# A change to a kernel

A Trainium2 kernel in raw Bass. Each change is traced through the code before it is run; then its result is given, and at the end why.

## The inputs

From the reference program:

~~~python
D_MODEL = 1024
BATCH = 1
SEQ = 256
DEPTH = 1
MIX_WIDTH = D_MODEL
POOL_WIDTH = MIX_WIDTH // 2
POOL_WINDOWS = (2, 4, 8, 16)
N_POOL_GROUPS = len(POOL_WINDOWS)
POOL_GROUP_DIM = POOL_WIDTH // N_POOL_GROUPS
ATTN_WIDTH = MIX_WIDTH - POOL_WIDTH
HEAD_DIM = 64
N_ATTN_HEADS = ATTN_WIDTH // HEAD_DIM
DILATED_BRANCHES = ((128, 1), (512, 4), (2048, 16))
ATTN_BLOCK = 128
IN_WIDTH = POOL_WIDTH + 3 * ATTN_WIDTH
N_REL_BUCKETS = 32
REL_MAX_EXACT = N_REL_BUCKETS // 2
REL_MAX_DISTANCE = 2048
N_EXPERTS = 32
TOP_K = 4
D_EXPERT = D_MODEL
SWIGLU_LIMIT = 7.0
SWIGLU_ALPHA = 1.702
MOE_BLOCK = 128
PLE_DIM = 256
NORM_EPS = 1e-6
NEG_INF = -1e30
DEPTH_2 = 2
N_A_LAYERS = DEPTH_2 // 2
N_B_LAYERS = DEPTH_2 - N_A_LAYERS
LRU_WIDTH = D_MODEL
LRU_HEADS = 8
LRU_BLOCK = LRU_WIDTH // LRU_HEADS
CONV_WIDTH = 4
LRU_C = 8.0
ATTN_HEADS = 16
ATTN_HEAD_DIM = 64
ATTN_WIDTH_2 = ATTN_HEADS * ATTN_HEAD_DIM
Q_BLOCK = 128
PEER_HEADS = 8
PEER_NKEYS = 128
PEER_TOPK = 16
PEER_QDIM = 256
def setup_inputs(seed=0):
    out = dict(first_inputs(seed))
    for name, value in second_inputs(seed + 1).items():
        if name != "x":
            out[name + "_2"] = value
    return out
def setup_inputs(seed=0):
    import zlib
    import numpy as np
    out = dict(_drawn_inputs(seed))
    spreads = {}
    factors = {'b_gate_up': 8.0,
     'b_down': 8.0,
     'g_ple': 6.614,
     'norm_mix_2': 5.139,
     'a_b_r_2': 8.0,
     'a_b_i_2': 8.0,
     'kv_norm_2': 14.609,
     'norm_ffn_2': 35.966,
     'norm_ple_2': 64.0,
     'final_norm_2': 8.045}
    for name, (base, spread) in spreads.items():
        noise = np.random.default_rng([zlib.crc32(name.encode()), seed]).standard_normal(out[name].shape)
        drawn = base * np.exp(spread * noise) if base else spread * noise
        out[name] = __import__('jax').numpy.asarray(drawn.astype(out[name].dtype))
    for name, factor in factors.items():
        out[name] = (out[name] * factor).astype(out[name].dtype)
    return out
~~~

## The kernel

This version passes the check below. Parts that the changes do not touch are left out, as marked.

~~~python
from contextlib import ExitStack
import numpy as np
import concourse.bass as bass
import concourse.mybir as mybir
F32 = mybir.dt.float32
F32R = mybir.dt.float32r
BF16 = mybir.dt.bfloat16
I32 = mybir.dt.int32
U32 = mybir.dt.uint32
ACT = mybir.ActivationFunctionType
ALU = mybir.AluOpType
AX_X = mybir.AxisListType.X
P = 128
T = 256
D = 1024
DT = D // P
TT = T // P
W = DT * T
BANK = 512
EPS = 1e-6
# ... lines 21 to 27 left out
EXPERTS, TOP_K = 32, 4
CAP = 64
# ... lines 30 to 38 left out
PH, PTOP, PKEYS = 8, 16, 128
ROWS, MORE_ROWS, MORE_AT = 8, 1, 168
ROW = 2 * D
UNITS = TT * PH
PICKS = UNITS * PTOP
SHARE = 2
SHARES = PTOP // SHARE
PHASES = 2 * TT
PHASE = PH * PTOP
TICKS = PHASE // SHARE
DIAGS = 8
SIDE = P // 2
LAST_MERGE = 56
BIG = 16 * ROW
ADD, PROJ, SQUARE, SCALE, TURN, GAIN, GATE, SIGMOID, GATED = 0, 0, 0, 1, 1, 2, 2, 6, 7
SQUARE2, SCALE2, TURN2, GAIN2 = 7, 8, 8, 9
KEY, VALUE, KEY_COPY, KEY_TURN, KEY_KEEP, VALUE_KEEP = 9, 13, 13, 14, 15, 17
QUERY, QUERY_COPY, QUERY_TURN, QUERY_KEEP = 17, 21, 21, 22
HEADS, GROUP, GROUPS = 22, 4, HEADS2 // 4
SOFT, LOGS, MASKED, SUMS, ARGUE, EXPS, CAUSAL, WEIGH, KEEP = 1, 2, 3, 3, 5, 5, 6, 6, 7
# ... lines 59 to 65 stand in the diff
MERGED_BEFORE = 8
SECOND_CHOICE = {0: 1, 1: 2, 3: 3}
THIRD_ASK, THIRD_COPY, THIRD_SCORE = (3, 4), 4, 5
ADD_NEXT, SQUARE_NEXT, SUM_NEXT, ROOT_NEXT, NORM_NEXT = 2, 3, 5, 6, 7
FIRST_NEXT, NEXT_CHUNKS, NEXT_COPY, ASK_HERE, ASK_NEXT = 8, 2, 12, 15, 23
# ... lines 71 to 78 left out
EARLY, RESIDENT = 16, 11
AHEAD = (EARLY, RESIDENT)
SCRATCH = 4096
C_IDENT, C_ONES, C_TRIU, C_NTRI, C_NONES, C_IOTA = (P * k for k in range(6))
# ... lines 83 to 105 left out
def plan():
    first, n = {}, 0
# ... lines 108 to 115 left out
        first[name] = n
        n += chunks
    return first
def ring_plan(first):
    begin, end = first["proj_0"], first["late"] + DT - 2
# ... lines 121 to 124 left out
def row_buffer(k):
    return k % ROWS if k < MORE_AT else (k - MORE_AT + ROWS) % (ROWS + MORE_ROWS)
ROW_COUNT = []
for _k in range(PHASES * PHASE):
    ROW_COUNT.append(sum(row_buffer(m) == row_buffer(_k) for m in range(_k + 1)))
def chosen(f, t):
    if f == 0:
        return [FIRST_CHOICES[t]] if t in FIRST_CHOICES else []
    now = [(PH * f + 2 + j // 4, j % 4) for j in range(24) if int(1.75 * j) == t]
    if f < PHASES - 1 and CHOOSE <= t < CHOOSE + 8:
        now.append((PH * (f + 1) + (t - CHOOSE) // 4, (t - CHOOSE) % 4))
# ... lines 136 to 141 stand in the diff
    def __init__(self, eng, sem):
        self.eng, self.sem, self.n, self.turns = eng, sem, 0, 0
    def mark(self, ins):
        ins.then_inc(self.sem, 1)
        self.n += 1
        return self.n
    def wait(self, n=None):
        self.eng.wait_ge(self.sem, self.turns + (self.n if n is None else n))
    def link(self, ins):
        self.mark(ins)
        self.wait()
    def enter(self, turn, per, begin=0):
# ... lines 154 to 157 left out
def program(nc, io, out):
    first = plan()
    slot, slot_loads, freed_by = ring_plan(first)
    with ExitStack() as ctx:
# ... lines 162 to 173 left out
        eps = sb("eps", [P, 2])
# ... lines 175 to 177 left out
        ps = ctx.enter_context(nc.psum_tensor("ps", [P, 8, BANK], F32))
        toeplitz = nc.dram_tensor("toeplitz", (HEADS1, P, SPAN), F32, kind="Internal").ap()
        bias_rows = nc.dram_tensor("bias_rows", (HEADS1, SPAN), F32, kind="Internal").ap()
        ident, ones = con[:, C_IDENT:C_IDENT + P], con[:, C_ONES:C_ONES + P]
        triu, ntri = con[:, C_TRIU:C_TRIU + P], con[:, C_NTRI:C_NTRI + P]
        nones, iota = con[:, C_NONES:C_NONES + P], con[:, C_IOTA:C_IOTA + P]
        def col(name, k=0):
            a, n = PARAMS[name]
            return par[:, a + k:a + k + 1]
        def tile(buf, c, n=T):
# ... lines 188 to 194 left out
        attn_loaded, bias_loaded = sem("attn_loaded"), sem("bias_loaded")
        x_ready, h_ready = sem("x_ready"), sem("h_ready")
        sq_ready, ss_done, rms_ready = sem("sq_ready"), sem("ss_done"), sem("rms_ready")
        eps_ready, p_loaded = sem("eps_ready"), sem("p_loaded")
# ... lines 199 to 212 left out
        S = {n: sem(n) for n in names}
# ... lines 214 to 216 left out
        kept_loaded = sem("kept_loaded")
        a_out_loaded, a_out_used = [sem(f"a_out_loaded{k}") for k in range(2)], sem("a_out_used")
        rows_loaded = [sem(f"rows_loaded{k}") for k in range(ROWS + MORE_ROWS)]
# ... lines 220 to 265 left out
        at = lambda a, n: big[:, CHAIN + a:CHAIN + a + n]
        xk, hd, hd2 = hT, xT[:, 0:D], xT[:, D:2 * D]
        k2, v2, q2 = at(0, 2 * D), at(2 * D, 2 * D), hd
        scr, gatebuf = at(4 * D, D), at(5 * D, D)
# ... lines 270 to 272 left out
        late = [at(k * D, D) for k in range(4)]
        g_arg, g_rest = (small[:, 3456 + SHARE * k:3456 + SHARE * (k + 1)] for k in range(2))
        ss, rt, rr = (small[:, 3400 + 16 * k:3416 + 16 * k] for k in range(3))
        PLE, LRU, FINAL, FFN = 0, 2, 4, 6
# ... lines 277 to 298 left out
        p_sum, p_rec, p_nmax = (small[:, 960 + k * UNITS:960 + (k + 1) * UNITS] for k in range(3))
        r_tok, r_neg = small[:, 1008:1009], small[:, 1009:1010]
        cv = small[:, 1024:1024 + PICKS]
        rows_at = small[:, 1280:1280 + PICKS].bitcast(U32)
        dots, acts, coef = (small[:, 1536 + k * PICKS:1536 + (k + 1) * PICKS] for k in range(3))
        diag_at = small[:, 2304:2304 + DIAGS * SIDE]
        fold = small[:, 2816:2816 + SIDE]
        def rows(n):
            b = row_buffer(n)
            if b < ROWS:
                return big[:, b * ROW:(b + 1) * ROW]
            return ring[:, CHAIN_RING:RING, :].rearrange("p k d -> p (k d)")
        def diagonal(n):
            return diag_at[:, n % DIAGS * SIDE:(n % DIAGS + 1) * SIDE]
        def sides_of_rows():
            return slice(0, SIDE), slice(SIDE, P)
        def merged(f):
            return MERGED_BEFORE + f + 1
        def tok_bank(f):
# ... lines 318 to 323 stand in the diff
            return (6, 4, 6, 6)[q]
        def update(q, i):
            return (0, 3, 6, 8)[q] + i
        def turn_no(q, i):
            return (0, 3, 6, 7)[q] + i
        def gains_before(q, i):
            return (0, 16, 32, 36)[q] + (0, 4, 12)[i]
        w_router = small[:, 3520:3520 + DT * EXPERTS]
        w_down_bias, w_first_proj = spare[0:EXPERTS, 0:D], [tile(spare, 1 + c, D) for c in range(2)]
# ... lines 333 to 344 left out
        def _(sync):
# ... lines 346 to 457 left out
                    sync.wait_ge(S["tile_done"], 1)
# ... lines 459 to 475 left out
            sync.wait_ge(w_used, first["proj_1"] + 2)
            sync.dma_start(pT[:, :], io["p2"][1]).then_inc(p_loaded, 16)
            sync.wait_ge(w_used, first["keys1_1"] + 1)
            for k in range(2 + DT):
                w = (io["ple_w_proj"] if k < 2 else io["ple_w_gate"])[1]
                c = k if k < 2 else k - 2
                if k < len(late):
                    sync.dma_start(late[k], w[c * P:(c + 1) * P, :]).then_inc(kept_loaded, 16)
                else:
                    load(first["late"] + k - len(late), w[c * P:(c + 1) * P, :])
# ... lines 486 to 492 stand in the diff
        @block.tensor
        def _(pe):
            def chunk(n):
                pe.wait_ge(w_loaded[slot[n]], 16 * slot_loads[n])
                return ring[:, slot[n], :]
# ... lines 498 to 590 left out
            def finish_bank(b):
                for c in range(5, DT):
                    pe.wait_ge(S["mix_ready"], 4 + (c - 4) + 1)
                    w = chunk(first["w_out"] + c)
                    for e in (2 * b, 2 * b + 1):
                        last = pe.matmul(half(0, e), w[:, e * P:(e + 1) * P], msrc(c), start=False, stop=(c == DT - 1),
                                         skip_group_check=True)
# ... lines 598 to 802 left out
                        last.then_inc(S["tile_done"], 1)
# ... lines 804 to 818 left out
                pe.wait_ge(S["sq_tile"], 2 * j + 2)
# ... lines 820 to 845 left out
            def out_tile(tt, cs):
                for c in cs:
                    pe.wait_ge(S["gated_ready"], tt * DT + c + 1)
                    pe.wait_ge(a_out_loaded[c // 6], (96, 32)[c // 6])
                    for e in range(DT):
                        last = pe.matmul(ps[:, OUT_TILE_BANK[tt] + e // 4, (e % 4) * P:(e % 4 + 1) * P], a_out[c][:, e * P:(e + 1) * P],
                                         tile(mT, c)[:, tt * P:(tt + 1) * P], start=(c == 0 and e % 4 == 0),
                                         stop=(c == DT - 1), skip_group_check=True)
                    if tt:
                        last.then_inc(a_out_used, 1)
                    elif c == DT - 1:
                        last.then_inc(S["tile_done"], 1)
            def second_branch(cs):
                if cs[0] == 0:
# ... lines 860 to 876 stand in the diff
                        w = ple_chunk(2 + c) if seg == "ple_" else chunk(first[f"{seg}{q}"] + c)
                        for z in range(2):
                            last = pe.matmul(ps[:, bank + z, :], src[:, blocks(c)], w[:, z * BANK:(z + 1) * BANK],
                                             start=(c == 0), stop=(c == DT - 1), skip_group_check=True)
                        last.then_inc(ple_used if seg == "ple_" else w_used, 1)
                def key_value(z, src, bank, cs):
                    for c in cs:
                        k = z * DT + c
                        if k < AHEAD[q]:
                            pe.wait_ge(kept_loaded, 16 * EARLY)
# ... lines 887 to 893 left out
                        last.then_inc(w_used if k >= AHEAD[q] else S["kept_used"], 1)
                def turned(src, bank):
                    for c in range(DT):
                        last = pe.transpose(ps[:, bank + c // 4, blocks(c % 4)], src[:, blocks(c)], ident)
                    return last
                def turn(i, bank):
                    pe.wait_ge(S["hs_ready"], turn_no(q, i) + 1)
                    turned(scr, bank).then_inc(S["h_turned"], 1)
                def gained(i, act_ops, dve_ops):
                    pe.wait_ge(S["hd_act"], gains_before(q, i) + act_ops)
                    pe.wait_ge(S["hd_dve"], gains_before(q, i) + dve_ops)
                def two(at_tick):
                    return range(2 * (t - at_tick), 2 * (t - at_tick) + 2) if at_tick <= t < at_tick + 4 else ()
                def project(tile_):
                    for c in range(2):
                        w = ple_chunk(c)
                        for z in range(2):
                            last = pe.matmul(ps[:, B + z, :], tile(pT, c)[:, blocks(tile_)], w[:, z * BANK:(z + 1) * BANK],
# ... lines 912 to 930 stand in the diff
                    pe.wait_ge(S["xk_ready"], update(q, 0) + 1)
                    pe.wait_ge(p_loaded, 16 * (5 + q // 2))
                    project(tt)
                if q == LAST - 1 and t == LAST_PROJ:
                    pe.wait_ge(S["xk_ready"], update(q, 1) + 1)
                    project(1)
                if t == TURN:
                    turn(0, A)
                if two(GATE):
                    if t == GATE:
# ... lines 941 to 963 left out
                for g in range(GROUPS):
# ... lines 965 to 978 left out
                    if t == HEADS + GROUP * g + SUMS:
# ... lines 980 to 982 left out
                        for b in range(2):
                            z = ps[:, bank + b, 0:2 * n * P].rearrange("p (i j t) -> p i j t", i=2, j=n)
                            two_heads = slice(2 * b, 2 * b + 2)
                            last = pe.matmul(z[:, :, tt, :], ntri, spm[:, two_heads, :], start=False, stop=True,
                                             skip_group_check=True)
                            if tt:
                                pe.matmul(z[:, :, 0, :], ntri, sp_all[:, two_heads, 0, :], start=False, stop=True,
                                          skip_group_check=True)
                                last = pe.matmul(z[:, :, 0, :], nones, spm[:, two_heads, :], start=False, stop=True,
                                                 skip_group_check=True)
# ... lines 993 to 1045 left out
            def residual(tt):
                pe.wait_ge(S["idx_ready"], PH)
                if tt:
                    pe.wait_ge(S["x_kept"], 2)
                for c in range(DT):
                    last = pe.transpose(ps[:, 4 + c // 4, (c % 4) * P:(c % 4 + 1) * P],
                                        tile(xT, c)[:, tt * P:(tt + 1) * P], ident)
                last.then_inc(S["h_turned"], 1)
# ... lines 1054 to 1059 stand in the diff
                            bank = out_bank(f) + (z if by_halves else r)
                            last = pe.matmul(ps[tokens_ if by_halves else at, bank, :], diagonal(k)[tokens_, :],
# ... lines 1062 to 1067 stand in the diff
                pe.matmul(ps[low, out_bank(f) + 1, :], ident[high, high], gatebuf[high, 0:BANK], start=True, stop=True,
                          skip_group_check=True)
                pe.matmul(ps[high, out_bank(f), :], ident[low, low], gatebuf[low, 0:BANK], start=True, stop=True,
                          skip_group_check=True).then_inc(S["tile_done"], 1)
            def first_queries(g, cs):
# ... lines 1073 to 1082 left out
                if cs[-1] == DT - 1:
                    last.then_inc(S["tile_done"], 1)
# ... lines 1085 to 1144 left out
            pe.wait_ge(S["x_kept"], 4)
            for f in range(1, PHASES):
                if f >= 2:
                    pe.wait_ge(S["scores_kept"], 4 + 4 * (f - 1))
                for t in range(TICKS):
                    if f == LAST and t == LAST_MERGE:
                        merge(f)
# ... lines 1152 to 1159 stand in the diff
            act.wait_ge(eps_ready, 2)
            for j in range(4):
                act.wait_ge(x_loaded[j], 16)
                act.activation(tile(mT, j, 512), tile(xT, j, 512), ACT.Square).then_inc(sq_ready, 1)
            act.wait_ge(ss_done, 1)
            act.activation(rs[:, 0:T], ps[:, 7, 0:T], ACT.Sqrt, scale=1.0 / D, bias=eps[:, 0:1]).then_inc(rms_ready, 1)
# ... lines 1166 to 1200 left out
            for tt in range(TT):
                act.wait_ge(S["htok_done"], tt + 1)
                for b in range(2):
                    act.activation(mT[:, tt * D + b * BANK:tt * D + (b + 1) * BANK], ps[:, 2 * tt + b, :], ACT.Copy,
                                   scale=r_col[:, tt:tt + 1]).then_inc(S["htok_ready"], 1)
            for tt in range(TT):
                act.wait_ge(S["neg_top"], tt + 1)
                act.activation(r_exp[:, tt * 4:tt * 4 + 4], r_max[:, tt * 8:tt * 8 + 4], ACT.Exp,
                               bias=r_nmax[:, tt:tt + 1], accum_out=r_sum[:, tt:tt + 1]).then_inc(S["gate_exp"], 1)
# ... lines 1210 to 1273 left out
                    act.activation(of_tile(buf, b, tt), of_tile(xT, b, tt), ACT.Square).then_inc(S["sq_tile"], 1)
            def tile_root(j):
                tt = j % TT
                bias = eps[:, 1:2] if LRU <= j < FINAL else eps[:, 0:1]
# ... lines 1278 to 1284 left out
                    act.wait_ge(S["tile_done"], 1)
# ... lines 1286 to 1305 left out
                    act.wait_ge(S["tile_done"], 3)
# ... lines 1307 to 1309 left out
            for tt in range(TT):
                here = slice(tt * P, (tt + 1) * P)
                for k, name in enumerate(("b_r", "b_i")):
                    act.wait_ge(S["gates_done"], 2 * tt + k + 1)
                    for h in range(DT):
                        act.activation(tile(lru[2 + k], h)[:, here], narrow(2 * k, h), ACT.Sigmoid,
                                       bias=col(name, h)).then_inc(S["ri_ready"], 1)
# ... lines 1317 to 1322 left out
                for b in range(2):
                    act.wait_ge(S["lru_e"], 2 * tt + b + 1)
                    act.activation(of_tile(lru[2], b, tt), of_tile(lru[5], b, tt), ACT.Sqrt).then_inc(S["lru_sqrt"], 1)
# ... lines 1326 to 1328 left out
            def chain(q, t):
                tt, A, B = q % TT, pair_a(q), pair_b(q)
# ... lines 1331 to 1334 left out
                halves = lambda buf, z: buf[:, z * BANK:(z + 1) * BANK]
                def square(i):
                    m = update(q, i)
                    act.wait_ge(S["xk_ready"], m + 1)
                    step.link(act.activation(scr, x, ACT.Square, accum_out=ss[:, m:m + 1]))
                    act.activation(rt[:, m:m + 1], ss[:, m:m + 1], ACT.Sqrt, scale=1.0 / D, bias=eps[:, 0:1])\
                        .then_inc(S["rms_kept"], 1)
                def gain(i, bank, *gains):
                    act.wait_ge(S["h_turned"], TT + turn_no(q, i) + 1)
                    for dst, name, at in gains:
# ... lines 1345 to 1368 stand in the diff
                        act.wait_ge(S["kept_used"], EARLY + RESIDENT + DT)
                    for z in range(2):
                        act.activation(halves(gatebuf, z), ps[:, A + z, :], ACT.Sigmoid).then_inc(S["gate_kept"], 1)
                if t == SQUARE2:
                    square(1)
                if q >= TT:
                    return
                if t == GAIN2:
                    gain(1, A, (hd, "kv_norm", 0), (hd2, "norm_mix", DT))
                if t == KEY_COPY:
                    act.wait_ge(S["kept_used"], EARLY * q + DT)
                    for z in range(2):
                        act.copy(halves(scr, z), ps[:, B + z, :]).then_inc(S["k_copied"], 1)
                if t == KEY_KEEP:
                    act.wait_ge(S["k_turned"], q + 1)
                    for z in range(2):
                        act.copy(halves(k2[:, tt * D:(tt + 1) * D], z), ps[:, B + z, :]).then_inc(S["k2_ready"], 1)
# ... lines 1386 to 1394 left out
                for g in reversed(range(GROUPS)):
# ... lines 1396 to 1403 left out
                    if t == HEADS + GROUP * g + LOGS:
                        a = a_buf[:, 0:cols]
                        step.wait()
                        act.activation(a, a, ACT.Ln, bias=1.0).then_inc(S["ln_ready"], 1)
# ... lines 1408 to 1410 left out
                    if t == HEADS + GROUP * g + KEEP:
                        act.wait_ge(S["o_done"], no + 1)
                        act.copy(gatebuf[:, 2 * g * P:2 * (g + 1) * P], ps[:, bank, 0:2 * P]).then_inc(S["o_ready"], 1)
                if t == SQUARE3:
                    square(2)
                if t == GAIN3:
                    gain(2, B, (hd, "norm_ffn", DT))
                for z in range(2):
                    if t == ASK_COPY[z]:
                        used_through(act, f"ask{z}_{q}", 8)
                        for b in range(2):
                            act.copy(halves(pq2[:, z * D:(z + 1) * D], b), ps[:, A + b, :]).then_inc(S["pq_ready"], 1)
                    if t == SCORE_KEEP[z]:
                        used_through(act, f"keys{z}_{q}", 1)
# ... lines 1425 to 1430 stand in the diff
                act.copy(gatebuf[low, 0:BANK], ps[low, out_bank(f) + 1, :]).then_inc(S["sums_kept"], 1)
            def queries(z, tt):
                if tt:
                    used_through(act, ("wqa", "wqb")[z], DT)
                else:
                    act.wait_ge(S["tile_done"], 8)
                if z:
                    act.wait_ge(S["scored"], 4 + tt)
                for b in range(2):
                    act.copy(tile(asked(z, tt), b, BANK), ps[:, ask_bank(z, tt) + b, :]).then_inc(S["pq_ready"], 1)
            def first_queries(gs):
                for g in gs:
                    es = QUERY_GROUPS[g]
                    act.wait_ge(S["tile_done"], 5 + g)
# ... lines 1445 to 1447 left out
            def keep(z):
                act.wait_ge(S["scored"], 4 + 2 * z)
                for b in range(2):
                    act.copy(tile(mT, 2 * z + b, BANK), ps[:, score_bank(z, 1) + b, :]).then_inc(S["scores_kept"], 1)
            def exps(n):
                act.wait_ge(S["cv_ready"], n + 1)
                u = n % UNITS
                e = cv[:, u * PTOP:(u + 1) * PTOP]
# ... lines 1456 to 1476 stand in the diff
            branch(1)
            first_queries([1])
            exps(0)
            for f in range(PHASES):
                for t in range(TICKS):
# ... lines 1482 to 1503 left out
                    if f == 0 and t in (6 * SHARES + 1, 7 * SHARES + 1):
                        tt = t // SHARES - 6
                        act.wait_ge(S["h_turned"], tt + 1)
                        for z in range(2):
                            act.copy(xk[:, tt * D + z * BANK:tt * D + (z + 1) * BANK], ps[:, 4 + z, :])\
                                .then_inc(S["x_kept"], 1)
                    if f == LAST and t == LAST_MERGE:
# ... lines 1511 to 1518 stand in the diff
            link, mark = step.link, step.mark
            def norm(k, gains, dsts=(hT,), sem_=h_ready):
                dve.wait_ge(rms_ready, k + 1)
                link(dve.reciprocal(rs[:, T:2 * T], rs[:, 0:T]))
                for dst, (name, at) in zip(dsts, gains):
                    for c in range(DT):
                        dve.scalar_tensor_tensor(tile(dst, c), tile(xT, c), col(name, at + c), rs[:, T:2 * T],
# ... lines 1526 to 1530 left out
            dve.memset(eps[:, 1:2], EPS * EPS).then_inc(eps_ready, 1)
            dve.memset(eps[:, 0:1], EPS).then_inc(eps_ready, 1)
            dve.wait_ge(par_loaded, 16)
            for c in range(DT):
                dve.wait_ge(x_loaded[c // 2], 16)
                dve.tensor_scalar(tile(hT, c), tile(xT, c), col("g_mix", c), None, ALU.mult).then_inc(S["u_ready"], 1)
            def sum_squares(j, to, src, at):
                dve.wait_ge(sq_ready, at + j + 1)
                ins = dve.tensor_tensor(to, to if j > 1 else tile(src, 0, 512), tile(src, j, 512), ALU.add)
# ... lines 1540 to 1771 left out
                dve.wait_ge(S["sq_tile"], 2 * j + 2)
# ... lines 1773 to 1787 left out
                dve.wait_ge(S["sq_tile"], 2 * (j if j < FINAL else j - 2) + 2)
# ... lines 1789 to 1848 left out
                    dve.wait_ge(S["tile_done"], 2)
# ... lines 1850 to 1899 left out
            def scanned(tt, b):
# ... lines 1901 to 1905 left out
                if tt:
                    begin, part = u[:, :, 0:1], corner_part[:, 0:4].unsqueeze(2)
# ... lines 1908 to 1930 left out
                    dve.wait_ge(S["tile_done"], 4)
# ... lines 1932 to 1973 left out
            def rows_of(n):
# ... lines 1975 to 1977 left out
                for which in range(2):
# ... lines 1979 to 1986 left out
                    link(dve.tensor_reduce(i12[:, which * PTOP:(which + 1) * PTOP], pk, AX_X, ALU.add))
# ... lines 1988 to 1990 left out
            def choose(n, piece):
                if piece < 2:
                    best_keys(n, piece)
                elif piece == 2:
                    best_pairs(n)
# ... lines 1996 to 2040 stand in the diff
                n = tt + 1
                x = xk[:, tt * D:(tt + 1) * D]
                halves = lambda buf, z: buf[:, z * BANK:(z + 1) * BANK]
                pair = lambda bank, cols: ps[:, bank:bank + 2, 0:cols // 2]
                sides = lambda buf, cols: buf[:, 0:cols].rearrange("p (b d) -> p b d", b=2)
                def add(bank):
                    for z in range(2):
                        ins = dve.tensor_tensor(halves(x, z), ps[:, bank + z, :], halves(x, z), ALU.add)
                    ins.then_inc(S["xk_ready"], 1)
                def rms(i):
                    m = update(q, i)
                    dve.wait_ge(S["rms_kept"], m + 1)
                    link(dve.reciprocal(rr[:, m:m + 1], rt[:, m:m + 1]))
                    return rr[:, m:m + 1]
                def scale(i):
                    dve.tensor_scalar(scr, x, rms(i), None, ALU.mult).then_inc(S["hs_ready"], 1)
                def gain(i, bank, *gains):
                    dve.wait_ge(S["h_turned"], TT + turn_no(q, i) + 1)
                    for dst, name, at in gains:
                        for c in range(4, DT):
                            dve.tensor_scalar(dst[:, c * P:(c + 1) * P], ps[:, bank + 1, (c - 4) * P:(c - 3) * P],
# ... lines 2062 to 2080 stand in the diff
                        link(dve.tensor_tensor(halves(gatebuf, z), ps[:, B + z, :], halves(gatebuf, z), ALU.mult))
                        ins = dve.tensor_tensor(halves(x, z), halves(gatebuf, z), halves(x, z), ALU.add)
                    ins.then_inc(S["xk_ready"], 1)
                if q >= TT:
                    if t == SCALE2:
                        r = rms(1)
                        dve.wait_ge(bias_loaded, 64)
                        for z in range(2):
                            dve.scalar_tensor_tensor(halves(scr, z), halves(x, z), r, halves(hd2, z),
                                                     op0=ALU.mult, op1=ALU.mult).then_inc(S["out_ready"], 1)
# ... lines 2091 to 2095 left out
                if t == VALUE_KEEP:
                    if q:
                        used_through(dve, f"kv{q}", 16 - RESIDENT)
                    else:
                        dve.wait_ge(S["kept_used"], EARLY)
# ... lines 2101 to 2127 left out
            def keep_sums(f):
                high = sides_of_rows()[1]
                dve.wait_ge(S["rows_used"], PHASE * f + (2 * LAST_MERGE if f == LAST else PHASE))
                dve.tensor_copy(gatebuf[high, 0:BANK], ps[high, out_bank(f), :]).then_inc(S["sums_kept"], 1)
# ... lines 2132 to 2138 left out
            for f in range(PHASES):
                for t in range(TICKS):
                    share(f, t)
                    if f == 0 and t in SECOND_CHOICE:
                        choose(1, SECOND_CHOICE[t])
                    if f == 0 and t == ADD_NEXT:
                        add_recurrent(1)
                    if f == 0 and t == SUM_NEXT:
                        sum_blocks(FFN + 1)
                    if f == 0 and t == NORM_NEXT:
                        tile_norm(FFN + 1, lambda c: col("norm_ffn", c))
                    if f == LAST and t == LAST_MERGE:
# ... lines 2151 to 2158 stand in the diff
            pool.dma_start(bias_rows, row).then_inc(S["toep_loaded"], 16)
            pool.wait_ge(S["toep_loaded"], 16)
            pool.dma_start(toeplitz, bias_rows.unsqueeze(1).broadcast_to((HEADS1, P, SPAN))).then_inc(S["toep_loaded"], 16)
            pool.wait_ge(S["toep_loaded"], 32)
            for h in range(HEADS1):
# ... lines 2164 to 2168 left out
            for n in range(2 * UNITS):
                pool.wait_ge(S["idx_ready"], n + 1)
                for k in range(n * PTOP, (n + 1) * PTOP):
                    if k >= MORE_AT + MORE_ROWS:
                        pool.wait_ge(S["rows_used"], k + 1 - ROWS - MORE_ROWS)
                    elif k >= MORE_AT:
                        pool.wait_ge(w_used, first["proj_0"])
                    elif k >= ROWS:
                        pool.wait_ge(S["rows_used"], k + 1 - ROWS)
# ... lines 2178 to 2185 left out
def kernel(**inputs):
# ... lines 2187 to 2192 left out
    def by_partition(w, blocks):
        e, rows, width = w.shape
# ... lines 2195 to 2243 left out
~~~

## The check

Each version is built for the chip and then run in the instruction-level simulator with its race detector on. The run must end, and the outputs must be finite and agree with the reference within bounds. A version can fail by a data race, a semaphore race, a deadlock, NaN or inf, wrong values, a read of memory that it has not written, or a refusal by the build. The simulator fills memory that was never written with NaN and refuses most reads of bytes that still belong to an earlier tile.

## Change 1, to the kernel above

~~~diff
--- before.py
+++ after.py
@@ -59,7 +59,6 @@
 MERGE, ADD3, SQUARE3, SCALE3, TURN3, GAIN3 = 39, 43, 43, 44, 44, 45
 ASK, ASK_COPY, SCORE, SCORE_KEEP = (45, 49), (49, 53), (49, 53), (50, 54)
 TOKENS, CHOOSE = 54, 51
-TAIL_TICKS = 9
 TANH_UNITS = 3, 4
 GELU_CUBE, GELU_SLOPE = 0.044715, (2.0 / np.pi) ** 0.5
 LAST, LAST_PROJ = PHASES - 1, 40
@@ -136,6 +135,8 @@
     return now
 def group_of(hp):
     return [hp in es for es in QUERY_GROUPS].index(True)
+def parts(f, t):
+    return range(SHARE) if (f, t) == (LAST, TICKS - 1) else range(0, SHARE, SHARE)
 def by_tanh(f, t):
     return 1 <= f <= TT and t // SHARES in TANH_UNITS
 class Tally:
@@ -318,6 +319,8 @@
             return (6, 0, 2, 0)[f]
         def out_bank(f):
             return (2, 4, 6, 4)[f]
+        def last_bank(c):
+            return (tok_bank(LAST), out_bank(LAST))[c // 4] + c % 4 // 2
         def pair_a(q):
             return (2, 0, 2, 2)[q]
         def pair_b(q):
@@ -486,7 +489,7 @@
             sync.dma_start(hd2, io["final_row"].partition_broadcast(P)).then_inc(bias_loaded, 16)
             for tt in range(TT):
                 for z in range(2):
-                    sync.wait_ge(S["out_ready"], 2 * tt + z + 1)
+                    sync.wait_ge(S["out_ready"], 2 * tt + (2 if tt else z + 1))
                     sync.dma_start(out[tt * P:(tt + 1) * P, z * BANK:(z + 1) * BANK], scr[:, z * BANK:(z + 1) * BANK])\
                         .then_inc(S["out_stored"], 16)
             sync.wait_ge(S["out_stored"], 64)
@@ -860,17 +863,17 @@
                     pe.wait_ge(S["yg_ready"], 2)
                 one_tile("a_y", hsrc, 1, 4, cs=cs)
             out_tile(0, range(DT))
+            def late_chunk(k):
+                if k >= len(late):
+                    return chunk(first["late"] + k - len(late))
+                pe.wait_ge(kept_loaded, 16 * (EARLY + len(late)))
+                return late[k]
             def chain(q, t):
                 tt, A, B = q % TT, pair_a(q), pair_b(q)
                 n = tt + 1
                 blocks = lambda c: slice(c * P, (c + 1) * P)
                 def ple_chunk(k):
-                    if q < TT:
-                        return chunk(first[f"proj_{q}"] + k)
-                    if k >= len(late):
-                        return chunk(first["late"] + k - len(late))
-                    pe.wait_ge(kept_loaded, 16 * (EARLY + len(late)))
-                    return late[k]
+                    return chunk(first[f"proj_{q}"] + k) if q < TT else late_chunk(k)
                 ple_used = w_used if q < TT else S["kept_used"]
                 def stationary(seg, src, bank, cs):
                     for c in cs:
@@ -912,19 +915,6 @@
                                              start=(c == 0), stop=(c == 1), skip_group_check=True)
                         if q < TT:
                             last.then_inc(w_used, 1)
-                if q == LAST:
-                    if t == TURN:
-                        pe.wait_ge(S["xk_ready"], update(q, 0) + 1)
-                        turned(xk[:, tt * D:(tt + 1) * D], A).then_inc(S["h_turned"], 1)
-                    if t == GATE:
-                        gained(0, 4, 4)
-                    if GATE <= t < GATE + 2:
-                        z = t - GATE
-                        for c in range(DT):
-                            last = pe.matmul(ps[:, A + z, :], hd[:, blocks(c)], ple_chunk(2 + c)[:, z * BANK:(z + 1) * BANK],
-                                             start=(c == 0), stop=(c == DT - 1), skip_group_check=True)
-                        last.then_inc(S["kept_used"], 1)
-                    return
                 if t == ADD:
                     merge(q)
                 if t == PROJ:
@@ -1054,6 +1044,9 @@
             def picks(f, t):
                 for k in range(f * PHASE + t * SHARE, f * PHASE + (t + 1) * SHARE):
                     pe.wait_ge(S["diags_ready"], k + 1)
+                    if k == PHASES * PHASE - 1:
+                        last_row(k)
+                        return
                     by_halves = f == LAST and t >= LAST_MERGE
                     for r, tokens_ in enumerate(sides_of_rows()):
                         for z, at in enumerate(sides_of_rows()):
@@ -1062,6 +1055,30 @@
                                              rows(k)[tokens_, D + z * BANK:D + (z + 1) * BANK],
                                              start=(k % PHASE == 0), stop=((k + 1) % PHASE == 0), skip_group_check=True)
                     last.then_inc(S["rows_used"], 1)
+            def last_row(k):
+                for z in range(2):
+                    for tokens_ in sides_of_rows():
+                        last = pe.matmul(ps[tokens_, out_bank(LAST) + z, :], diagonal(k)[tokens_, :],
+                                         rows(k)[tokens_, D + z * BANK:D + (z + 1) * BANK],
+                                         start=False, stop=True, skip_group_check=True)
+                    last.then_inc(S["tile_done"], 1)
+            def ending():
+                blocks = lambda c: slice(c * P, (c + 1) * P)
+                x, gate = xk[:, D:2 * D], pair_a(LAST)
+                for z in range(2):
+                    pe.wait_ge(S["xk_ready"], update(LAST, z) + 1)
+                    for c in range(4 * z, 4 * z + 4):
+                        last = pe.transpose(ps[:, last_bank(c), blocks(c % 2)], x[:, blocks(c)], ident)
+                    last.then_inc(S["h_turned"], 1)
+                for part in range(2):
+                    for z in range(2):
+                        for c in range(4 * part, 4 * part + 4):
+                            if z == 0:
+                                pe.wait_ge(S[("hd_act", "hd_dve")[c % 4 // 2]], gains_before(LAST, 0) + 2 * part + c % 2 + 1)
+                            last = pe.matmul(ps[:, gate + z, :], hd[:, blocks(c)], late_chunk(2 + c)[:, z * BANK:(z + 1) * BANK],
+                                             start=(c == 0), stop=(c == DT - 1), skip_group_check=True)
+                        if part:
+                            last.then_inc(S["kept_used"], 1)
             def merge(f):
                 low, high = sides_of_rows()
                 pe.wait_ge(S["sums_kept"], 2 * f + 2)
@@ -1152,8 +1169,7 @@
                         pe.wait_ge(S["tile_done"], merged(f))
                     picks(f, t)
                     chain(f - 1, t)
-            for t in range(TAIL_TICKS):
-                chain(3, t)
+            ending()
         @block.scalar
         def _(act):
             step = Tally(act, act_step)
@@ -1345,24 +1361,13 @@
                         for c in range(4):
                             act.activation(dst[:, c * P:(c + 1) * P], ps[:, bank, c * P:(c + 1) * P], ACT.Copy,
                                            scale=col(name, at + c)).then_inc(S["hd_act"], 1)
-                if t == ADD and q < LAST:
+                if t == ADD:
                     keep_sums(q)
-                if t == SQUARE and q < LAST:
+                if t == SQUARE:
                     square(0)
                 if t == GAIN:
                     gain(0, A, (hd, "norm_ple", q // TT * DT))
-                    if q == LAST:
-                        act.wait_ge(S["out_stored"], 32)
-                        square(0)
-                if t == SIGMOID and q == LAST:
-                    m = update(q, 0)
-                    act.wait_ge(S["hs_ready"], turn_no(q, 0) + 1)
-                    for z in range(2):
-                        act.wait_ge(S["kept_used"], EARLY + RESIDENT + DT + z + 1)
-                        act.activation(halves(gatebuf, z), ps[:, A + z, :], ACT.Sigmoid, scale=rr[:, m:m + 1])\
-                            .then_inc(S["gate_kept"], 1)
-                    act.activation(rt[:, 15:16], eps[:, 0:1], ACT.Sqrt)
-                elif t == SIGMOID:
+                if t == SIGMOID:
                     if q < TT:
                         used_through(act, f"ple_{q}", 8)
                     else:
@@ -1425,6 +1430,35 @@
                         act.wait_ge(S["idx_ready"], PH * (q + 2))
                         for b in range(2):
                             act.copy(tile(mT, 2 * z + b, BANK), ps[:, B + b, :]).then_inc(S["scores_kept"], 1)
+            def ending():
+                x, m = xk[:, D:2 * D], update(LAST, 0)
+                halves = lambda buf, z: buf[:, z * BANK:(z + 1) * BANK]
+                for z in range(2):
+                    act.wait_ge(S["h_turned"], TT + turn_no(LAST, 0) + z + 1)
+                    for c in range(2):
+                        act.activation(halves(hd, z)[:, c * P:(c + 1) * P], ps[:, last_bank(4 * z + c), c * P:(c + 1) * P], ACT.Copy,
+                                       scale=col("norm_ple", DT + 4 * z + c)).then_inc(S["hd_act"], 1)
+                act.wait_ge(S["xk_ready"], update(LAST, 1) + 1)
+                act.wait_ge(S["out_stored"], 32)
+                step.link(act.activation(scr, x, ACT.Square, accum_out=ss[:, m:m + 1]))
+                act.activation(rt[:, m:m + 1], ss[:, m:m + 1], ACT.Sqrt, scale=1.0 / D, bias=eps[:, 0:1])\
+                    .then_inc(S["rms_kept"], 1)
+                act.wait_ge(S["hs_ready"], turn_no(LAST, 0) + 1)
+                for z in range(2):
+                    act.wait_ge(S["kept_used"], EARLY + RESIDENT + DT + z + 1)
+                    act.activation(halves(gatebuf, z), ps[:, pair_a(LAST) + z, :], ACT.Sigmoid, scale=rr[:, m:m + 1])\
+                        .then_inc(S["gate_kept"], 1)
+                    if z:
+                        act.activation(rt[:, 15:16], eps[:, 0:1], ACT.Sqrt)
+                    act.wait_ge(S["xk_ready"], update(LAST, 2 + z) + 1)
+                    act.activation(halves(scr, z), halves(x, z), ACT.Square, accum_out=ss[:, m + 1 + z:m + 2 + z])\
+                        .then_inc(S["sq_tile"], 1)
+                act.wait_ge(S["sq_tile"], 14)
+                act.wait_ge(eps_ready, 3)
+                act.activation(rt[:, m + 1:m + 2], ss[:, m + 2:m + 3], ACT.Sqrt, scale=1.0 / D, bias=rt[:, m + 2:m + 3])\
+                    .then_inc(S["rms_kept"], 1)
+                act.wait_ge(S["hs_ready"], turn_no(LAST, 0) + 4)
+                act.activation(halves(scr, 0), halves(gatebuf, 0), ACT.Copy, scale=rr[:, m + 1:m + 2]).then_inc(S["out_ready"], 1)
             def keep_sums(f):
                 low = sides_of_rows()[0]
                 act.wait_ge(S["rows_used"], PHASE * f + (2 * LAST_MERGE if f == LAST else PHASE))
@@ -1456,21 +1490,23 @@
                 act.activation(e, e, ACT.Exp, scale=r_tok if n < PH else 1.0, bias=p_nmax[:, u:u + 1],
                                accum_out=p_sum[:, u:u + 1]).then_inc(S["cv_exp"], 1)
             def share(f, t):
-                n = f * TICKS + t
-                k = n * SHARE
-                act.wait_ge(S["dots_ready"], n + 1)
-                at = slice(k % PICKS, k % PICKS + SHARE)
-                if by_tanh(f, t):
-                    act.activation(acts[:, at], g_arg, ACT.Tanh, scale=GELU_SLOPE).then_inc(S["gelu_ready"], 1)
-                else:
-                    act.activation(acts[:, at], dots[:, at], ACT.Gelu_apprx_tanh, scale=1.0 if f else r_tok)\
-                        .then_inc(S["gelu_ready"], 1)
-                act.wait_ge(S["coef_ready"], n + 1)
-                for k in range(n * SHARE, (n + 1) * SHARE):
-                    if k >= DIAGS:
-                        act.wait_ge(S["rows_used"], k + 1 - DIAGS)
-                    act.activation(diagonal(k), fold, ACT.Copy, scale=coef[:, k % PICKS:k % PICKS + 1])\
-                        .then_inc(S["diags_ready"], 1)
+                for i, begin in enumerate(parts(f, t)):
+                    n = f * TICKS + t + i
+                    k = (f * TICKS + t) * SHARE + begin
+                    size = SHARE // len(parts(f, t))
+                    act.wait_ge(S["dots_ready"], n + 1)
+                    at = slice(k % PICKS, k % PICKS + size)
+                    if by_tanh(f, t):
+                        act.activation(acts[:, at], g_arg, ACT.Tanh, scale=GELU_SLOPE).then_inc(S["gelu_ready"], 1)
+                    else:
+                        act.activation(acts[:, at], dots[:, at], ACT.Gelu_apprx_tanh, scale=1.0 if f else r_tok)\
+                            .then_inc(S["gelu_ready"], 1)
+                    act.wait_ge(S["coef_ready"], n + 1)
+                    for k in range(k, k + size):
+                        if k >= DIAGS:
+                            act.wait_ge(S["rows_used"], k + 1 - DIAGS)
+                        act.activation(diagonal(k), fold, ACT.Copy, scale=coef[:, k % PICKS:k % PICKS + 1])\
+                            .then_inc(S["diags_ready"], 1)
             tile_squares(mT, 0, 16)
             first_queries([0])
             tile_root(FFN)
@@ -1511,8 +1547,7 @@
                         keep_sums(f)
                     if f:
                         chain(f - 1, t)
-            for t in range(TAIL_TICKS):
-                chain(3, t)
+            ending()
         @block.vector
         def _(dve):
             step = Tally(dve, dve_step)
@@ -1996,45 +2031,79 @@
                 else:
                     rows_of(n)
             def share(f, t):
-                n = f * TICKS + t
                 u = f * PH + t // SHARES
+                u16 = u % UNITS
                 if t == 0:
                     dve.wait_ge(S["tok_ready"], f + 1)
                 tok = ps[:, tok_bank(f):tok_bank(f) + 2, :].rearrange("p b d -> p (b d)")
-                for k in range(n * SHARE, (n + 1) * SHARE):
-                    dve.wait_ge(rows_loaded[row_buffer(k)], 16 * ROW_COUNT[k])
-                    r = rows(k)[:, 0:D]
-                    ins = dve.scalar_tensor_tensor(r, r, 1.0, tok, op0=ALU.mult, op1=ALU.mult,
-                                                   accum_out=dots[:, k % PICKS:k % PICKS + 1])
+                for i, begin in enumerate(parts(f, t)):
+                    n = f * TICKS + t + i
+                    first_row = (f * TICKS + t) * SHARE + begin
+                    size = SHARE // len(parts(f, t))
+                    at = slice(first_row % PICKS, first_row % PICKS + size)
+                    for k in range(first_row, first_row + size):
+                        dve.wait_ge(rows_loaded[row_buffer(k)], 16 * ROW_COUNT[k])
+                        r = rows(k)[:, 0:D]
+                        ins = dve.scalar_tensor_tensor(r, r, 1.0, tok, op0=ALU.mult, op1=ALU.mult,
+                                                       accum_out=dots[:, k % PICKS:k % PICKS + 1])
+                        if by_tanh(f, t):
+                            mark(ins)
                     if by_tanh(f, t):
-                        mark(ins)
-                u16 = u % UNITS
-                at = slice(n * SHARE % PICKS, n * SHARE % PICKS + SHARE)
-                if by_tanh(f, t):
-                    step.wait()
-                    link(dve.scalar_tensor_tensor(g_arg, dots[:, at], GELU_CUBE, dots[:, at], op0=ALU.mult, op1=ALU.mult))
-                    dve.scalar_tensor_tensor(g_arg, g_arg, 1.0, dots[:, at], op0=ALU.add, op1=ALU.mult)\
-                        .then_inc(S["dots_ready"], 1)
-                else:
-                    ins.then_inc(S["dots_ready"], 1)
-                if t % SHARES == 0:
-                    dve.wait_ge(S["cv_exp"], u + 1)
-                    link(dve.reciprocal(p_rec[:, u16:u16 + 1], p_sum[:, u16:u16 + 1]))
+                        step.wait()
+                        link(dve.scalar_tensor_tensor(g_arg, dots[:, at], GELU_CUBE, dots[:, at], op0=ALU.mult, op1=ALU.mult))
+                        dve.scalar_tensor_tensor(g_arg, g_arg, 1.0, dots[:, at], op0=ALU.add, op1=ALU.mult)\
+                            .then_inc(S["dots_ready"], 1)
+                    else:
+                        ins.then_inc(S["dots_ready"], 1)
+                    if t % SHARES == 0:
+                        dve.wait_ge(S["cv_exp"], u + 1)
+                        link(dve.reciprocal(p_rec[:, u16:u16 + 1], p_sum[:, u16:u16 + 1]))
+                        if by_tanh(f, t):
+                            link(dve.tensor_scalar(p_rec[:, u16:u16 + 1], p_rec[:, u16:u16 + 1], 0.5, None, ALU.mult))
                     if by_tanh(f, t):
-                        link(dve.tensor_scalar(p_rec[:, u16:u16 + 1], p_rec[:, u16:u16 + 1], 0.5, None, ALU.mult))
-                if by_tanh(f, t):
-                    mark(dve.scalar_tensor_tensor(g_rest, dots[:, at], p_rec[:, u16:u16 + 1], cv[:, at],
-                                                  op0=ALU.mult, op1=ALU.mult))
-                for which, piece in chosen(f, t):
-                    choose(which, piece)
-                dve.wait_ge(S["gelu_ready"], n + 1)
-                if by_tanh(f, t):
-                    step.wait()
-                    dve.scalar_tensor_tensor(coef[:, at], acts[:, at], 1.0, g_rest, op0=ALU.add, op1=ALU.mult)\
-                        .then_inc(S["coef_ready"], 1)
-                else:
-                    dve.scalar_tensor_tensor(coef[:, at], acts[:, at], p_rec[:, u16:u16 + 1], cv[:, at],
-                                             op0=ALU.mult, op1=ALU.mult).then_inc(S["coef_ready"], 1)
+                        mark(dve.scalar_tensor_tensor(g_rest, dots[:, at], p_rec[:, u16:u16 + 1], cv[:, at],
+                                                      op0=ALU.mult, op1=ALU.mult))
+                    for which, piece in chosen(f, t):
+                        choose(which, piece)
+                    dve.wait_ge(S["gelu_ready"], n + 1)
+                    if by_tanh(f, t):
+                        step.wait()
+                        dve.scalar_tensor_tensor(coef[:, at], acts[:, at], 1.0, g_rest, op0=ALU.add, op1=ALU.mult)\
+                            .then_inc(S["coef_ready"], 1)
+                    else:
+                        dve.scalar_tensor_tensor(coef[:, at], acts[:, at], p_rec[:, u16:u16 + 1], cv[:, at],
+                                                 op0=ALU.mult, op1=ALU.mult).then_inc(S["coef_ready"], 1)
+            def ending():
+                x, m = xk[:, D:2 * D], update(LAST, 0)
+                halves = lambda buf, z: buf[:, z * BANK:(z + 1) * BANK]
+                dve.wait_ge(S["x_kept"], 4)
+                for z in range(2):
+                    dve.wait_ge(S["tile_done"], merged(LAST) + z + 1)
+                    dve.tensor_tensor(halves(x, z), ps[:, out_bank(LAST) + z, :], halves(x, z), ALU.add)\
+                        .then_inc(S["xk_ready"], 1)
+                for z in range(2):
+                    dve.wait_ge(S["h_turned"], TT + turn_no(LAST, 0) + z + 1)
+                    for c in range(2, 4):
+                        dve.tensor_scalar(halves(hd, z)[:, c * P:(c + 1) * P], ps[:, last_bank(4 * z + c), (c - 2) * P:(c - 1) * P],
+                                          col("norm_ple", DT + 4 * z + c), None, ALU.mult).then_inc(S["hd_dve"], 1)
+                dve.wait_ge(S["rms_kept"], m + 1)
+                dve.reciprocal(rr[:, m:m + 1], rt[:, m:m + 1]).then_inc(S["hs_ready"], 1)
+                dve.wait_ge(bias_loaded, 64)
+                for z in range(2):
+                    dve.wait_ge(S["gate_kept"], 2 * LAST + z + 1)
+                    link(dve.tensor_tensor(halves(gatebuf, z), ps[:, pair_b(LAST) + z, :], halves(gatebuf, z), ALU.mult))
+                    dve.tensor_tensor(halves(x, z), halves(gatebuf, z), halves(x, z), ALU.add).then_inc(S["xk_ready"], 1)
+                    dve.wait_ge(S["xk_ready"], update(LAST, 2 + z) + 1)
+                    dve.tensor_tensor(halves(gatebuf, z), halves(x, z), halves(hd2, z), ALU.mult).then_inc(S["hs_ready"], 1)
+                    if z == 0:
+                        dve.wait_ge(S["sq_tile"], 13)
+                        dve.tensor_scalar(rt[:, m + 2:m + 3], ss[:, m + 1:m + 2], 1.0 / D, EPS, ALU.mult, ALU.add)\
+                            .then_inc(eps_ready, 1)
+                dve.wait_ge(S["rms_kept"], m + 2)
+                r = rr[:, m + 1:m + 2]
+                dve.reciprocal(r, rt[:, m + 1:m + 2]).then_inc(S["hs_ready"], 1)
+                dve.wait_ge(S["hs_ready"], turn_no(LAST, 0) + 4)
+                dve.tensor_scalar(halves(scr, 1), halves(gatebuf, 1), r, None, ALU.mult).then_inc(S["out_ready"], 1)
             mask2 = triu.unsqueeze(1).broadcast_to((P, 4, P))
             def chain(q, t):
                 tt, A, B = q % TT, pair_a(q), pair_b(q)
@@ -2062,19 +2131,14 @@
                                               col(name, at + c), None, ALU.mult).then_inc(S["hd_dve"], 1)
                 if t == ADD:
                     dve.wait_ge(S["x_kept"], 2 * tt + 2)
-                    if q < LAST:
-                        keep_sums(q)
+                    keep_sums(q)
                     dve.wait_ge(S["tile_done"], merged(q))
                     dve.wait_ge(S["rows_used"], PHASE * (q + 1))
                     add(out_bank(q))
-                if t == SCALE and q < LAST:
+                if t == SCALE:
                     scale(0)
                 if t == GAIN:
                     gain(0, A, (hd, "norm_ple", q // TT * DT))
-                    if q == LAST:
-                        m = update(q, 0)
-                        dve.wait_ge(S["rms_kept"], m + 1)
-                        dve.reciprocal(rr[:, m:m + 1], rt[:, m:m + 1]).then_inc(S["hs_ready"], 1)
                 if t == GATED:
                     for z in range(2):
                         dve.wait_ge(S["gate_kept"], 2 * q + z + 1)
@@ -2151,8 +2215,7 @@
                         keep_sums(f)
                     if f:
                         chain(f - 1, t)
-            for t in range(TAIL_TICKS):
-                chain(3, t)
+            ending()
         @block.gpsimd
         def _(pool):
             pool.wait_ge(S["row_ready"], 1)
~~~

### Trace

1. Hunks in order.
- `TAIL_TICKS` removed; `parts` added, splitting tick (3, 63) into single rows 510 and 511.
- `last_bank(c)`: banks 0,0,1,1,4,4,5,5 for c = 0..7.
- Sync: both stores of tile 1 wait on `out_ready` 4.
- PE: `late_chunk` lifted out; the `q == LAST` block of `chain` removed; `last_row` (banks 4, 5, `tile_done`); `ending` (`xk_ready`, `h_turned`, `hd_act`, `hd_dve`, `kept_used`, banks 0, 1, 4, 5, 2, 3).
- ACT: `LAST` branches removed; `ending` (`hd`, `scr`, `ss`, `rt`, `gatebuf`, `sq_tile`, `eps_ready`); `share` by parts.
- DVE: `share` by parts; `ending`; `LAST` branches removed.
- `chain` now runs for q = 0..2 only.

2. `share` by parts. For ordinary ticks `range(0, 2, 2)` gives one part, size 2, and n and k are unchanged. At (3, 63): i=0 gives n=255, row 510; i=1 gives n=256, row 511. `dots_ready`, `gelu_ready` and `coef_ready` reach 257 on both engines, and `diags_ready` reaches 512. `by_tanh(3, ·)` is false and 63 % 8 = 7. `chosen(3, 63)` is empty: int(1.75·23) = 40 and f = `PHASES - 1`. Nothing is run twice.

3. Is the lost `rows_used` increment for row 511 needed? The count now ends at 511. The highest remaining waits are ACT 512 − 8 = 504, pool 512 − 9 = 503, `keep_sums(3)` 384 + 112 = 496, and the chain add for q=2 at 384. The wait for 512 went with `chain(3, ·)`, so every remaining wait is met.

4. `tile_done`. `merged(3)` = 12, and PE waits for 12 at `LAST_MERGE`. `last_row` then gives 13 (bank 4) and 14 (bank 5), and DVE waits for 13 and 14. DVE reads bank 4 while PE still writes bank 5, which is a different bank. The Trainium skill, "TensorE: Matmul & The Clock Gate", states that matmuls complete in program order, so the increment on the second half covers both halves and row 510. The operands equal the `by_halves` form as far as printed (`bank = out_bank(f) + z`, `ps[tokens_, ...]`).

5. `xk_ready`. Before `ending` the count is 3 + 3 + 2 = 8 = `update(3, 0)`. DVE then gives 9 and 10 (adds) and 11 and 12 (gated adds). PE waits for 9 and 10. ACT waits for 10 before the whole square, then 11 and 12. DVE waits for 11 and 12 on itself before reading `x` again. The counts agree.

6. Transposes and banks.
- z=0 writes banks 0, 1 (`tok_bank(3)`), whose last DVE read is the dot of row 511. That dot leads through `dots_ready` 257, `coef_ready`, `diags_ready` 512 and `last_row` to the transposes, so it is ordered.
- z=1 writes banks 4, 5 after `xk_ready` 10, which the add from bank 5 posts. Bank 4's read posted 9, already awaited.
- Does the reader find its block? PE writes c to `last_bank(c)`, `blocks(c % 2)`. ACT reads c=0,1 at bank 0 (or 4), blocks 0, 1. DVE reads c=2,3 at bank 1 (or 5), blocks (c − 2) = 0, 1. These match, and the two engines stay on separate banks.
- `h_turned` stands at 2 + 3 + 3 + 1 = 9; the waits are 2 + 7 + z + 1 = 10 and 11.

7. Gate matmuls. `hd_act` and `hd_dve` stand at `gains_before(3, 0)` = 36. ACT posts 37, 38 for blocks 0, 1 and 39, 40 for blocks 4, 5; DVE does the same for 2, 3 and 6, 7. PE waits for 36 + 2·part + c%2 + 1: c=0 → act 37, c=3 → dve 38, c=4 → act 39, c=7 → dve 40. All match. The groups interleave over banks 2 and 3, one group per bank with `start` at c=0. By the Trainium skill, "PSUM — Partial Sum Buffer", a start clears only its own bank, so the other group survives. ACT's sigmoid of q=2 read banks 2, 3 earlier; its `gate_kept` increments lead through DVE's gated add to `xk_ready`. `kept_used` goes 16 + 11 + 8 = 35 to 36, 37, and ACT waits for 36, 37.

8. First statistic, m = 8. `rms_kept` stands at 8; ACT posts 9 and DVE waits for 9. `hs_ready` stands at 7 (`turn_no(3, 0)`); the reciprocal posts 8 and ACT waits for 8. The square into `scr` follows `out_stored` 32, when only tile 0's two stores can have been issued. `gate_kept` waits are 7 and 8.

9. `gatebuf` and `x` in the last loop. The sigmoid writes half z, then DVE multiplies with bank 6 + z (written by `project(1)` at f=3, t=40, earlier on PE), links, adds into `x`, waits, and rewrites `gatebuf` with `x · hd2`. ACT's whole read of `x` is linked and precedes `gate_kept` 7, so DVE's write of `x` follows it. PE's transposes of `x` precede `kept_used` 36. `hs_ready` gets 9, 10, then 11 from the last reciprocal, and both waits are 7 + 4 = 11.

10. Is there a wait cycle? ACT sigmoid 0 → DVE posts 11 → ACT square 0 posts `sq_tile` → DVE posts `eps_ready` 3. ACT sigmoid 1 → `gate_kept` 8 → DVE posts 12 → square 1 → sqrt → `rms_kept` 10 → reciprocal. No step waits on a later one, given the `sq_tile` count.

11. `sq_tile` 13 and 14 need a prior count of 12. The waits are `2 * j + 2`, two increments per tile. With `PLE, LRU, FINAL, FFN = 0, 2, 4, 6` and the norm's `j if j < FINAL else j - 2`, j = 7 gives 2·5 + 2 = 12. That constant of the passing code fits 12 as the top. The calls of `tile_squares` are largely left out.

12. Values and columns. `rt[10]` = ss9/D + EPS, and `rt[9]` = sqrt(ss10/D + rt[10]), which is the full rms. Columns 9 and 10 are inside 16 and are written before they are read; the dummy sqrt uses column 15. The output is x·hd2·r, the same as the old form. `eps_ready` is 2 after the memsets, and the early wait for 2 precedes the third increment through long chains.

13. `scr` at the end. ACT writes half 0 three times (whole square, half square, copy); the link and its `sq_tile` 14 wait separate them. DVE writes half 1 after `rms_kept` 10, which follows ACT's square of half 1 through that same wait.

14. `out_ready`. 3 and 4 come from two engines in either order, and sync waits only for 4. Tile 0's waits for 1 and 2 precede `out_stored` 32, which ACT awaits before the whole square, and 3 is posted only after that square.

15. Weighing. No fault appears in the printed lines. The riskiest new access is the z=1 transposes over banks 4, 5 just read by DVE, closed by `pe.wait_ge(S["xk_ready"], update(LAST, z) + 1)`. The least visible item is the `sq_tile` base of 12, inferred in step 11. The version should pass.

Verdict before the run: it passes the check (chance of passing: 82 in 100).

### Result

The version passed the check. It also gave the right result on a Trainium2 chip.

## Why change 1 passed

A near version failed with a data race:

~~~text
PsumBankConflict: PSUM bank conflict (core 0): Activation READ(ps) and the earlier DVE READ(ps) both use PSUM bank 0, partitions 0-31, and nothing orders them: the earlier instruction is DVE instruction #3014 and engine Activation is only synchronized with DVE instructions through #3011.
[cut]
~~~

From that version to this one:

~~~diff
--- before.py
+++ after.py
@@ -320,4 +320,6 @@
         def out_bank(f):
             return (2, 4, 6, 4)[f]
+        def last_bank(c):
+            return (tok_bank(LAST), out_bank(LAST))[c // 4] + c % 4 // 2
         def pair_a(q):
             return (2, 0, 2, 2)[q]
@@ -1067,5 +1069,5 @@
                     pe.wait_ge(S["xk_ready"], update(LAST, z) + 1)
                     for c in range(4 * z, 4 * z + 4):
-                        last = pe.transpose(ps[:, tok_bank(LAST) + z, blocks(c % 4)], x[:, blocks(c)], ident)
+                        last = pe.transpose(ps[:, last_bank(c), blocks(c % 2)], x[:, blocks(c)], ident)
                     last.then_inc(S["h_turned"], 1)
                 for part in range(2):
@@ -1435,5 +1437,5 @@
                     act.wait_ge(S["h_turned"], TT + turn_no(LAST, 0) + z + 1)
                     for c in range(2):
-                        act.activation(halves(hd, z)[:, c * P:(c + 1) * P], ps[:, tok_bank(LAST) + z, c * P:(c + 1) * P], ACT.Copy,
+                        act.activation(halves(hd, z)[:, c * P:(c + 1) * P], ps[:, last_bank(4 * z + c), c * P:(c + 1) * P], ACT.Copy,
                                        scale=col("norm_ple", DT + 4 * z + c)).then_inc(S["hd_act"], 1)
                 act.wait_ge(S["xk_ready"], update(LAST, 1) + 1)
@@ -2083,5 +2085,5 @@
                     dve.wait_ge(S["h_turned"], TT + turn_no(LAST, 0) + z + 1)
                     for c in range(2, 4):
-                        dve.tensor_scalar(halves(hd, z)[:, c * P:(c + 1) * P], ps[:, tok_bank(LAST) + z, c * P:(c + 1) * P],
+                        dve.tensor_scalar(halves(hd, z)[:, c * P:(c + 1) * P], ps[:, last_bank(4 * z + c), (c - 2) * P:(c - 1) * P],
                                           col("norm_ple", DT + 4 * z + c), None, ALU.mult).then_inc(S["hd_dve"], 1)
                 dve.wait_ge(S["rms_kept"], m + 1)
~~~

The tightest place is the gain step of the new `ending()`. After PE transposes half z of `x`, ACT (blocks 0, 1) and DVE (blocks 2, 3) both wait on the same `h_turned` value, 10 and then 11, and neither waits for the other. Their PSUM reads may therefore overlap.

The rule is from the Trainium skill, "PSUM — Partial Sum Buffer": two engines on one bank and quadrant at once collide, reads against reads and disjoint columns included. The message applies the same rule.

`last_bank(c)` keeps the readers apart. It gives banks 0, 0, 1, 1, 4, 4, 5, 5, so ACT reads banks 0 and 4 and DVE reads banks 1 and 5. The passing `chain` did the same in `gain`: ACT read `ps[:, bank, ...]` and DVE read `ps[:, bank + 1, ...]`.

The near version put all four blocks of a half in `ps[:, tok_bank(LAST) + z, ...]`, bank 0 for z = 0. Its message names an Activation read and DVE read #3014 on bank 0. These are the gain reads, since the diff moves no other reads and the conflict is gone after it.

Reusing banks 4 and 5 is safe because the z = 1 transposes follow `pe.wait_ge(S["xk_ready"], update(LAST, z) + 1)`, value 10, posted by the add out of bank 5. The passing version also gave the right result on the chip.

The trace in hindsight. The forecast was right. Step 6 decided it: it matched blocks to banks and found ACT and DVE on separate banks, though it did not name the read-against-read rule. Step 15 ranked the transposes over banks 4 and 5 as riskiest; the near version broke instead on the two readers sharing a bank. Step 11 inferred the `sq_tile` base of 12 from one wait, with the calls left out; steps 4 to 8 took their starting counts from constants of the passing code. The finished, race-free run settles these counts.

To carry over. When ScalarE and VectorE split the reading of one PSUM result and wait on the same semaphore value, compute the bank each one reads. Disjoint columns of one bank still collide, even when both only read.
